# A change to a kernel

A Trainium2 kernel in raw Bass. Each change is traced through the code before it is run; then its result is given, and at the end why.

## The inputs

From the reference program:

~~~python
D_MODEL = 1024
BATCH = 1
SEQ = 1024
DEPTH = 1
DEC_BATCH = 8
DEC_SEQ = 1
PAST_LEN = 1024
PAGE_SIZE = 128
DIL_GROUPS = ((128, 1), (512, 4), (2048, 16))
N_GROUPS = len(DIL_GROUPS)
HEADS_PER_GROUP = 4
ATT_HEADS = N_GROUPS * HEADS_PER_GROUP
ATT_HEAD_DIM = 64
ATT_WIDTH = ATT_HEADS * ATT_HEAD_DIM
ATT_OUT_WIDTH = HEADS_PER_GROUP * ATT_HEAD_DIM
ALIBI_EXP = 8.0
DN_HEADS = 4
DN_HEAD_DIM = 128
DN_WIDTH = DN_HEADS * DN_HEAD_DIM
DN_CONV = 4
DN_CHUNK = 64
DT_MIN = 1e-3
DT_MAX = 1e-1
D_FF = 2816
FFN_CONV = 3
DEEPNORM_ALPHA = (2 * DEPTH) ** 0.25
DEEPNORM_BETA = (8 * DEPTH) ** -0.25
LN_EPS = 1e-5
RMS_EPS = 1e-6
OFF_DN_QKV = 3 * ATT_WIDTH
OFF_DN_Z = OFF_DN_QKV + 3 * DN_WIDTH
OFF_DN_BETA = OFF_DN_Z + DN_WIDTH
OFF_DN_A = OFF_DN_BETA + DN_HEADS
OFF_GATE = OFF_DN_A + DN_HEADS
IN_WIDTH = OFF_GATE + 2 * D_MODEL
kernel_name = 'hybrid_dilated_attn_gated_deltanet_convffn_deepnorm_step'
~~~

The reference program's inputs, by name, type and shape:

~~~text
x_prompt: float32 [1, 1024, 1024]
x_sample: float32 [8, 1, 1024]
cache_kv_w128: float32 [1, 8, 128, 2, 4, 64]
cache_kv_w512: float32 [1, 8, 512, 2, 4, 64]
cache_kv_w2048: float32 [1, 8, 1024, 2, 4, 64]
state_dn_conv: float32 [1, 8, 3, 1536]
state_dn_S: float32 [1, 8, 4, 128, 128]
state_ffn_conv: float32 [1, 8, 2, 2816]
w_in: float32 [1, 1024, 6408]
w_dn_conv: float32 [1, 4, 1536]
dn_a_log: float32 [1, 4]
dn_dt_bias: float32 [1, 4]
dn_onorm_w: float32 [1, 128]
w_att_out: float32 [1, 256, 1024]
w_dn_out: float32 [1, 512, 1024]
w_o: float32 [1, 1024, 1024]
ln1_g: float32 [1, 1024]
ln1_b: float32 [1, 1024]
w_up: float32 [1, 1024, 5632]
w_ffn_conv: float32 [1, 3, 2816]
b_ffn_conv: float32 [1, 2816]
w_down: float32 [1, 2816, 1024]
ln2_g: float32 [1, 1024]
ln2_b: float32 [1, 1024]
~~~

## The kernel

This version passes the check below. Parts that the changes do not touch are left out, as marked.

~~~python
import numpy as np
import concourse.bass as bass
from concourse import mybir
from collections import namedtuple
from contextlib import ExitStack
F32 = mybir.dt.float32
F32R = mybir.dt.float32r
ALU = mybir.AluOpType
ACT = mybir.ActivationFunctionType
AX = mybir.AxisListType
P = 128
D_MODEL, SEQ, SAMPLES = 1024, 1024, 8
# ... lines 13 to 16 left out
DN_H, DN_D = 4, 128
# ... lines 18 to 23 left out
OFF_Z = OFF_DN + 3 * DN_H * DN_D
OFF_BA = OFF_Z + DN_H * DN_D
# ... lines 26 to 37 left out
TILES = SEQ // P
# ... lines 39 to 69 left out
HB = P // 2
QB = HB // 2
D_TRI, D_NEG, D_ONE, D_LEV, D_IDQ, D_END = np.cumsum([0, P, P, P, 5 * QB, QB]).tolist()
Later = namedtuple("Later", "sem spent")
def third(j):
    return slice(j * TW, (j + 1) * TW)
def build(nc, I, O):
    ctx = ExitStack()
    with ctx:
        def sem(name):
            return ctx.enter_context(nc.semaphore(name))
        def held(stack, name, shape, dt=F32):
            return stack.enter_context(nc.sbuf_tensor(name, shape, dt))
# ... lines 83 to 98 left out
        ident = cst[:, C_ID:C_ID + P]
# ... lines 100 to 127 left out
        with middle:
# ... lines 129 to 159 left out
            part = ExitStack()
            with part:
                abuf = held(part, "abuf", [P, 3, 4, 66])
                amx = held(part, "amx", [P, 8, 4])
                ao = held(part, "ao", [P, 4, 64])
                of = held(part, "of", [P, 4, P])
                ATm = held(part, "ATm", [P, 2, 4 * P])
                us, XT, S = (held(part, n, [P, 4 * P]) for n in ("us", "XT", "S"))
                Xw, Loff, Yw = (held(part, n, [P, 4, HB]) for n in ("Xw", "Loff", "Yw"))
                LTq, XTq, Lo32, X, Y = (held(part, n, [P, 4, QB]) for n in ("LTq", "XTq", "Lo32", "X", "Y"))
                Lb = [held(part, f"Lb{n}", [P, 4, QB]) for n in range(2)]
                gT = held(part, "gT", [DN_H * TILES, P])
                qkt = held(part, "qkt", [P, 8, P])
                four = lambda ap: ap.rearrange("p (h k) -> p h k", h=4)
                XTf = four(XT[:])
            part = ExitStack()
            with part:
                sS = held(part, "sS", [P, DN_H, SAMPLES, P])
                sin = held(part, "sin", [P, 16, SAMPLES])
                s64 = held(part, "s64", [P, 8, 64])
# ... lines 180 to 185 stand in the diff
            with ExitStack() as zone:
                hf = held(zone, "hf", [P, KT, TOK])
            hl = held(late, "hl", [P, KT, TOK], F32R)
            ab = held(late, "ab", [P, 2 + TOK])
            cc = held(late, "cc", [P, TOK])
            gl = held(late, "gl", [P, TOK])
            fstate = held(late, "fstate", [P, FT, SAMPLES, 2])
# ... lines 193 to 204 left out
        with ExitStack() as part:
            dwh = held(part, "dwh", [P, KT - 1, PIECES[-1] * P], F32R)
            dwl = held(part, "dwl", [P, KT - 1, PIECES[-1] * P], F32R)
            dws = held(part, "dws", [P, KT - 3, PIECES[-1] * P])
        U = ctx.enter_context(nc.psum_tensor("U", [P, 3, 512], F32))
        B34 = ctx.enter_context(nc.psum_tensor("B34", [P, 2, 512], F32))
        B56 = ctx.enter_context(nc.psum_tensor("B56", [P, 2, 512], F32))
        B7 = ctx.enter_context(nc.psum_tensor("B7", [P, 512], F32))
# ... lines 213 to 233 left out
        small_step = sem("small_step")
# ... lines 235 to 247 left out
        ds_in, ds_pe, ds_act, ds_dve, ds_scaled, ds_prod, ds_new, ds_o = (
            sem(n) for n in ("ds_in", "ds_pe", "ds_act", "ds_dve", "ds_scaled", "ds_prod", "ds_new", "ds_o"))
        half_set = sem("half_set")
        v_turned_out, v_spread, half_merged = sem("v_turned_out"), sem("v_spread"), sem("half_merged")
# ... lines 252 to 262 left out
        x_turned, y_done, y_taken, z_done, x_added, zt_done = (
            sem("x_turned"), sem("y_done"), sem("y_taken"), sem("z_done"), sem("x_added"), sem("zt_done"))
        ks_done, r_ready, qs_taken, u_done, u_taken, od_done, o_ready, s_ready = (
            sem("ks_done"), sem("r_ready"), sem("qs_taken"), sem("u_done"), sem("u_taken"), sem("od_done"),
            sem("o_ready"), sem("s_ready"))
        o_squared, o_summed, o_rooted, on_ready, on_done, of_ready, of_high, of_low = (
            sem("o_squared"), sem("o_summed"), sem("o_rooted"), sem("on_ready"), sem("on_done"), sem("of_ready"),
            sem("of_high"), sem("of_low"))
        ae_ready, ae_exp, ao_ready, ao_done, ao_high, ao_low = (
            sem("ae_ready"), sem("ae_exp"), sem("ao_ready"), sem("ao_done"), sem("ao_high"), sem("ao_low"))
        gate_stored, dn_step, shifted, state_stored = (
            [sem("gate_stored0"), sem("gate_stored1")], sem("dn_step"), sem("shifted"), sem("state_stored"))
# ... lines 275 to 280 stand in the diff
        s_sum, s_low_dve, w_sum, evicted, q_step = (
            Later(s, TILES) for s in (decay_weighted, at_ready, r_ready, o_summed, on_ready))
        quad_in, hid_out, res_saved = (Later(s, 16 * TILES) for s in (kq_in, v_in, dn_in))
        res_back = [Later(s, 16 * TILES) for s in (z_in, att_in, g_in)]
        hid_in = [Later(s, n) for s, n in ((dcst_in, 16), (ds_in, 16), (values_in, 80), (samp_in, 112), (kv_stored, 48), (squared, 2 * TILES))]
        def since(eng, s, n):
            eng.wait_ge(s.sem, n + s.spent)
# ... lines 288 to 308 left out
            def link(self, ins):
                self.n += 1
                ins.then_inc(self.s, 1)
                self.eng.wait_ge(self.s, self.base + self.n)
# ... lines 313 to 346 left out
        LO, HI = slice(0, HB), slice(HB, P)
        QUARTER = [slice(n * QB, (n + 1) * QB) for n in range(4)]
        def quarter_blocks(which=range(4)):
            for h in range(DN_H):
                for n in which:
                    yield h, n, QUARTER[n], slice(h * QB, (h + 1) * QB)
        QUARTERS = 18
        LEVELS = 6
        class Beside:
# ... lines 356 to 358 left out
            def run(self, n):
                end = min(self.c + n, QUARTERS * self.units)
                for c in range(self.c, end):
                    x, q = c // QUARTERS, c % QUARTERS
                    if q == 0:
                        self.start_unit(self.u + x, (self.par + x) % 2)
                    self.quarter(self.u + x, (self.par + x) % 2, q // 6, q % 6)
                self.c = end
            def rest(self):
                self.run(QUARTERS * self.units)
# ... lines 369 to 380 left out
        HALF_STATE = SAMPLES // 2 * P
# ... lines 382 to 404 left out
        def two(q):
            return slice(2 * q, 2 * q + 2)
        LN_BANKS = ((B34[:, 0, :], B34[:, 1, :]), (B56[:, 0, :], B56[:, 1, :]), (B34[:, 0, :], B34[:, 1, :]))
# ... lines 408 to 418 left out
        BANK_X, BANK_Y, BANK_Z = B34[:, :, 0:TQ], B56[:, :, 0:TQ], U[:, 0:2, 0:TQ]
        flat = lambda t: t.rearrange("p k t -> p (k t)")
        fp = lambda t: t.bitcast(F32)
        halves = (slice(0, TH), slice(TH, TOK))
        ks_of = (slice(0, KH), slice(KH, KT))
# ... lines 424 to 428 left out
        def place(p):
            n = SLOT[p]
            if n < 4:
                c = slice(n % 2 * KH * P, (n % 2 + 1) * KH * P)
# ... lines 433 to 450 left out
        def _(sp):
# ... lines 452 to 470 left out
            def turned_out(f, par):
                sp.wait_ge(rows_turned, f + 1)
                for q in range(4):
                    dst = tok_scr[bass.ds(f, 1)].squeeze(0).rearrange("(n t) (q e) -> q t n e", t=QB, e=QB)[q]
                    sp.dma_start(dst, pre[QUARTER[q], par, 3:3 + SEQ].rearrange("t (n e) -> t n e", e=QB)).then_inc(
# ... lines 476 to 586 left out
            for h in range(DN_H):
                sp.dma_start(sS[:, h], I["sS"][:, h]).then_inc(state_in[h], 16)
# ... lines 589 to 597 left out
            sp.dma_start(v_scr, vrow[:]).then_inc(v_out.sem, 16)
# ... lines 599 to 606 left out
            def state_out(h):
                sp.wait_ge(ds_new, 2 * h + 2)
                sp.dma_start(O["sS"][:, h], sS[:, h]).then_inc(state_stored, 16)
# ... lines 610 to 699 left out
        def _(pool):
# ... lines 701 to 743 left out
            def key_values(h):
                pool.wait_ge(v_spread, 16)
                pool.wait_ge(ds_dve, 2)
# ... lines 747 to 800 left out
        def _(pe):
# ... lines 802 to 913 left out
            for n in range(18):
                dst = (B34, B56, B7)[n // 8]
                dst = dst[0:SAMPLES, n % 8 // 4, n % 4 * P:(n % 4 + 1) * P] if n < 16 else \
                    B7[0:SAMPLES, (n - 16) * P:(n - 15) * P]
                ins = nc.tensor.matmul(dst, qkv[:, n, SEQ:TOK], ident, start=True, stop=True)
            step(ins)
            beside.run(S_FILLS[0])
            pe.wait_ge(samp_act, 2)
            for n in range(3):
                ins = nc.tensor.matmul(B34[:, n // 2, n % 2 * 256:n % 2 * 256 + 256], cst[0:SAMPLES, C_R:C_FOLD],
                                       sq[:, n, 0, :], start=True, stop=True)
            step(ins)
            beside.run(S_FILLS[1])
# ... lines 927 to 931 left out
            nc.tensor.matmul(B56[0:DN_H * TILES, 0, 0:P], gall.rearrange("p t h -> p (t h)"), tri, start=True,
                             stop=True).then_inc(cf_pe, 1)
            beside.run(S_FILLS[2])
            pe.wait_ge(g_turned, 1)
            pe.wait_ge(samp_dve, 1)
            nc.tensor.matmul(B7[0:4, 0:P], sm[:, 0, :], ident, start=True, stop=True)
            ins = nc.tensor.matmul(B7[0:4, P:P + SAMPLES], sm[0:SAMPLES, 1, :], ident[0:SAMPLES, 0:SAMPLES],
# ... lines 939 to 941 left out
            step(nc.tensor.matmul(B34[0:SAMPLES, 0, 0:4], sm[0:4, 4:6, :].rearrange("p a c -> p (a c)"),
                                  ident[0:4, 0:4], start=True, stop=True))
            pe.wait_ge(samp_dve, 3)
            step(nc.tensor.matmul(B56[:, 0, 0:4], cst[0:SAMPLES, C_R:C_FOLD], sm[0:SAMPLES, 6, :],
                                  start=True, stop=True))
            beside.run(S_FILLS[3])
# ... lines 948 to 951 left out
            for n in range(3):
                nc.tensor.matmul(B7[0:SAMPLES, 0:256], ident[0:SAMPLES, 0:SAMPLES], self_p[:, n, :], start=False,
                                 stop=n == 2)
            nc.tensor.matmul(B7[0:SAMPLES, 256:260], rt[:], sm[:, 7, :], start=True, stop=False)
            for n in range(3):
                ins = nc.tensor.matmul(B7[0:SAMPLES, 256:260], ident[0:SAMPLES, 0:SAMPLES], self_s[:, n, :],
                                       start=False, stop=n == 2)
            step(ins)
            beside.run(S_FILLS[4])
            pe.wait_ge(samp_dve, 5)
            for n in range(2):
                ins = nc.tensor.matmul(B34[:, 1, n * SAMPLES:(n + 1) * SAMPLES], o8[:, n * P:(n + 1) * P],
                                       ident[0:SAMPLES, 0:SAMPLES], start=True, stop=True)
            step(ins)
            beside.rest()
            heads = [(h, slice(h * P, (h + 1) * P)) for h in range(DN_H)]
            def turned(t):
                pe.wait_ge(on_ready, t + 1)
                for h, c in heads:
                    ins = nc.tensor.transpose(B7[:, c], of[:, h, :], ident)
                ins.then_inc(on_done, 1)
            def state_read(t):
# ... lines 974 to 979 left out
                for h, c in heads:
                    nc.tensor.matmul(B34[:, 0, c], dqk[:, t % 2, 4 + h, :], S[:, c], start=True, stop=True)
                for h, c in heads:
                    ins = nc.tensor.matmul(B34[:, 1, c], dqk[:, t % 2, h, :], S[:, c], start=True, stop=True)
                ins.then_inc(ks_done, 1)
            def updates(t):
# ... lines 986 to 988 left out
                for h, c in heads:
                    ins = nc.tensor.matmul(B34[:, 0, c], XT[:, c], us[:, c], start=True, stop=True)
                ins.then_inc(u_done, 1)
            def outputs(t):
# ... lines 993 to 995 left out
                for h, c in heads:
                    nc.tensor.matmul(B34[:, 1, c], ATm[:, t % 2, c], us[:, c], start=True, stop=True)
                for h, c in heads:
                    ins = nc.tensor.matmul(B34[:, 0, c], kd[:, t % 2, h, :], us[:, c], start=True, stop=True)
                ins.then_inc(od_done, 1)
            for i, u, units in tiles():
# ... lines 1002 to 1006 left out
                if i == TILES:
                    state_read(TILES - 1)
                    beside.run(5)
                    updates(TILES - 1)
                    beside.run(3)
# ... lines 1012 to 1015 left out
                beside.run(f_keys)
# ... lines 1017 to 1019 left out
                for h, c in heads:
                    nc.tensor.matmul(B34[:, 0, c], dqk[:, i % 2, 4 + h, :], dqk[:, i % 2, 4 + h, :], start=True, stop=True)
                    ins = nc.tensor.matmul(B34[:, 1, c], dqk[:, i % 2, 4 + h, :], dqk[:, i % 2, h, :], start=True,
                                           stop=True)
                ins.then_inc(front_done, 1)
                beside.run(f_mask)
                beside.run(f_x)
                for lv in range(LEVELS):
                    if lv == 0:
                        pe.wait_ge(x_turned, i + 1)
# ... lines 1030 to 1032 left out
                    if lv < LEVELS - 2:
                        for h, n, r, c in quarter_blocks():
                            ins = nc.tensor.matmul(B56[r, 1, c], Lb[(lv + 1) % 2][r, h, :], X[r, h, :], start=True,
                                                   stop=True)
                    elif lv == LEVELS - 2:
                        for h, n, r, c in quarter_blocks((0, 2)):
                            ins = nc.tensor.matmul(B56[QUARTER[n + 1], 1, c], Lo32[r, h, :], X[r, h, :], start=True,
                                                   stop=True)
                    else:
                        pe.wait_ge(xt_diag, i * 2 + 1)
                        for h in range(DN_H):
                            ins = nc.tensor.matmul(B56[HI, 1, h * HB:(h + 1) * HB], Loff[LO, h, :], Xw[LO, h, :],
                                                   start=True, stop=True)
                    ins.then_inc(y_done, 1)
                    if i > 0 and lv in (1, 3, 4):
                        if lv == 1:
                            beside.run(f_level[lv])
                        (state_read, updates, outputs)[lv // 2 if lv < 4 else 2](i - 1)
                    if lv == 5:
                        beside.run(f_level[lv])
                        pe.wait_ge(ao_ready, i + 1)
                        pe.wait_ge(s_ready, i + 1)
                        for n in range(2):
                            ins = nc.tensor.transpose(B34[:, 0, n * P:(n + 1) * P], ao[:].rearrange(
                                "p h e -> p (h e)")[:, n * P:(n + 1) * P], ident)
                        ins.then_inc(ao_done, 1)
                    if lv not in (1, 5) or i == 0 and lv == 1:
                        beside.run(f_level[lv] + (2 if i == 0 and lv in (1, 3, 4) else 0))
# ... lines 1061 to 1067 left out
                    elif lv == LEVELS - 2:
                        for h, n, r, c in quarter_blocks((1,)):
                            ins = nc.tensor.matmul(B56[r, 0, c], XTq[r, h, :], Y[r, h, :], start=True, stop=True)
                        ins.then_inc(z_done, 1)
                        for h, n, r, c in quarter_blocks((1, 3)):
                            ins = nc.tensor.matmul(B7[QUARTER[n - 1], c], Y[r, h, :], XTq[r, h, :], start=True, stop=True)
# ... lines 1074 to 1078 left out
                    beside.run(f_scan[lv])
                beside.rest()
            beside = Beside(U_BRANCH - BESIDE_SAMPLES, (U_BRANCH - BESIDE_SAMPLES) % 2, BESIDE_SAMPLES, quarter, start_unit)
            beside.run(14)
            pe.wait_ge(of_low, TILES)
            pe.wait_ge(ds_dve, 1)
            nc.tensor.matmul(B34[:, 0, 0:64], dcst[0:SAMPLES, D_ONE:D_ONE + P],
                             sdiag[:].rearrange("s x b h -> s (x b h)"), start=True, stop=True).then_inc(ds_pe, 1)
            beside.run(3)
            pe.wait_ge(ds_act, 2)
            one = dcst[:, D_ONE:D_ONE + 1]
            nc.tensor.matmul(B34[0:64, 1, 0:1], s64[:, 0, :], one, start=True, stop=True).then_inc(ds_pe, 1)
            beside.run(3)
            pe.wait_ge(rs_ready, 1)
            nc.tensor.matmul(B34[:, 1, 64:128], s64[0:64, 1, 0:1].to_broadcast([64, P]), ident[0:64, 0:64], start=True,
                             stop=True).then_inc(ds_pe, 1)
# ... lines 1095 to 1113 stand in the diff
            beside.rest()
            dbank = (B34[:, 0, :], B34[:, 1, :], B56[:, 0, :])
            def branch(f, par, skip_wait):
                u = f + U_BRANCH
                pe.wait_ge(w_lo, u + 1)
                for j in range(THIRDS):
                    if not skip_wait:
# ... lines 1121 to 1144 left out
            def ln_spread(ln, j):
                pe.wait_ge(ln_root, ln * THIRDS + j + 1)
                for w in range(SPOTS):
                    ins = nc.tensor.matmul(spread[j][1][:, w * SPOT:(w + 1) * SPOT],
                                           lst[0:SPOT, j, 8 + w:9 + w].to_broadcast([SPOT, P]), ident[0:SPOT, 0:SPOT],
# ... lines 1150 to 1189 left out
            def first_tile():
                pe.wait_ge(w_lo, U_FFN + 1)
                for j in range(THIRDS):
# ... lines 1193 to 1196 left out
                    for q in range(PAIRS):
                        pe.wait_ge(h_low, j * PAIRS + q + 1)
                        ffn_slice(OPEN_A[j], 0, j, slice(2 * q, 2 * q + 2), q == 0, q == PAIRS - 1)
# ... lines 1200 to 1204 left out
                    ffn_slice(OPEN_B[j], 1, j, slice(0, 2), last=False)
                    if j == 0:
                        ln_stats(0, 2)
                    ffn_slice(OPEN_B[j], 1, j, slice(2, KT), first=False)
# ... lines 1209 to 1223 left out
            def quad_product(w, p):
                weight_low(pe, w, p)
                (wa, wb), (xa, xb), bank = place(p), LEFT[p], INTO[p]
                for q in range(2):
                    for k in range(KH):
                        c, t = slice(k * P, (k + 1) * P), slice(q * TQ, (q + 1) * TQ)
# ... lines 1230 to 1257 left out
            for n, f0, u0, before, x in pieces():
                if f0 + n == FT:
                    break
                if f0 == 0:
                    pe.wait_ge(w_lo, u0 + 1)
                    parts = [(0, (2,)), (1, (2,)), (0, (0, 1)), (1, (0, 1))] + [(n, range(THIRDS)) for n in range(2, KT)]
                    for n, js in parts:
                        k = HID_ORDER[n]
                        since(pe, hid_low_dve, n + 1)
                        c = slice(k * P, (k + 1) * P)
# ... lines 1268 to 1285 left out
            for j, f, s in last_slices():
# ... lines 1287 to 1290 left out
                for k in ks:
                    c = slice(k * P, (k + 1) * P)
# ... lines 1293 to 1301 left out
        def _(act):
# ... lines 1303 to 1306 left out
            def high(u, par):
                act.wait_ge(w_in[par], (u - par) * 8 + 16)
                after(act, slice_done, u * 3 - 3)
                nc.scalar.activation(wh[:, par, :], stage[:, par, :], ACT.Copy).then_inc(w_hi, 1)
            def take(u, j, dst):
                act.wait_ge(slice_done, u * 3 + (j + 1))
                nc.scalar.activation(dst, U[:, j, 0:TW], ACT.Copy).then_inc(taken, 1)
            high(0, 0)
            for i, (a, b) in enumerate(X_PIECES):
                act.wait_ge(x_in[i], 16)
                for k in range(a, b):
                    nc.scalar.activation(xh[:, k, :], xraw[:, k, :], ACT.Copy).then_inc(x_hi, 1)
                if i == 0:
                    act.wait_ge(wba_in, 16)
                    nc.scalar.activation(wbr[:, :, 0:8], wba[:], ACT.Copy).then_inc(wba_split, 1)
# ... lines 1322 to 1338 left out
            for b, par, g, n, prev, kind in blocks_of(act, next_bias):
# ... lines 1340 to 1354 left out
                nc.scalar.activation(vtok[:, par, :], B7[:, 0:256], ACT.Copy).then_inc(v_taken, 1)
# ... lines 1356 to 1366 left out
                if parts == 2:
                    src, dst = B56[:, :, :], pts[:].rearrange("p (a c) k -> p a (c k)", a=2)
                else:
                    src = B56[:].rearrange("p a (c t k) -> p a c t k", t=2, k=P)[:, :, :, 0, :]
                    dst = pts[:].rearrange("p (a c t) k -> p a c t k", a=2, t=2)[:, :, :, 0, :]
                nc.scalar.activation(dst, src, ACT.Copy).then_inc(pt_taken, 1)
# ... lines 1373 to 1399 left out
            nc.scalar.activation(flat[:, 0:1024], B34[0:SAMPLES, :, :], ACT.Copy)
            nc.scalar.activation(flat[:, 1024:2048], B56[0:SAMPLES, :, :], ACT.Copy)
            nc.scalar.activation(flat[:, 2048:2304], B7[0:SAMPLES, 0:256], ACT.Copy).then_inc(samp_act, 1)
            act.wait_ge(samp_act, 1)
            nc.scalar.activation(sq[:, :, 0, :], sq[:, :, 0, :], ACT.Copy, scale=HD ** -0.5).then_inc(samp_act, 1)
            beside.run(S_FILLS[0])
            act.wait_ge(samp_pe, 2)
            nc.scalar.activation(qb[:, 0:2, :], B34[:, 0, :], ACT.Copy)
            nc.scalar.activation(qb[:, 2, :], B34[:, 1, 0:256], ACT.Copy).then_inc(samp_act, 1)
            beside.run(S_FILLS[1])
            act.wait_ge(cf_pe, 1)
            nc.scalar.activation(gT[:], B56[0:DN_H * TILES, 0, 0:P], ACT.Copy).then_inc(g_turned, 1)
# ... lines 1412 to 1415 left out
            nc.scalar.activation(onh[:], cst[:, C_ON:C_ON + 1], ACT.Copy, scale=0.5).then_inc(cf_act, 1)
            beside.run(S_FILLS[2])
# ... lines 1418 to 1432 left out
            beside.run(S_FILLS[3])
            act.wait_ge(cf_dve, 2)
            decay_of(0)
            beside.run(S_FILLS[4])
            act.wait_ge(samp_pe, 7)
            osp = B34[:, 1, 0:2 * SAMPLES].rearrange("p (n b) -> p n b", n=2)
            nc.scalar.activation(oh[:, 0:2, SEQ:TOK], osp, ACT.Copy).then_inc(ao_high, 1)
# ... lines 1440 to 1442 left out
            def decayed_out(t):
                act.wait_ge(ks_done, t + 1)
                after(act, of_low, t)
                for h in range(DN_H):
                    ins = nc.scalar.activation(of[:, h, :], B34[:, 1, h * P:(h + 1) * P], ACT.Identity, bias=0.0,
                                               scale=cf[:, 1, t * DN_H + h:t * DN_H + h + 1])
                ins.then_inc(qs_taken, 1)
            def update_of(t):
                act.wait_ge(u_done, t + 1)
                nc.scalar.activation(us[:], B34[:, 0, :], ACT.Copy, scale=-1.0).then_inc(u_taken, 1)
# ... lines 1453 to 1468 left out
            def out_high(t):
                act.wait_ge(of_ready, t + 1)
                nc.scalar.activation(oh[:, 2:6, t * P:(t + 1) * P], of[:], ACT.Copy).then_inc(of_high, 1)
# ... lines 1472 to 1476 left out
            for i, u, units in tiles():
# ... lines 1478 to 1480 left out
                if i == TILES:
                    out_high(TILES - 2)
                    decayed_out(TILES - 1)
                    beside.run(5)
                    update_of(TILES - 1)
                    beside.run(3)
# ... lines 1487 to 1492 left out
                beside.run(f_keys)
                beside.run(f_mask)
                beside.run(f_x)
                for lv in range(LEVELS):
                    act.wait_ge(y_done, i * LEVELS + (lv + 1))
                    if lv < LEVELS - 1:
                        nc.scalar.activation(Y[:], four(B56[:, 1, 0:4 * QB]), ACT.Copy).then_inc(y_taken, 1)
                    else:
                        nc.scalar.activation(Yw[HI], four(B56[HI, 1, 0:4 * HB]), ACT.Copy).then_inc(y_taken, 1)
                    if lv == LEVELS - 2:
# ... lines 1503 to 1505 left out
                        for n in range(2):
                            nc.scalar.activation(Xw[QUARTER[n], :, n * QB:(n + 1) * QB], X[QUARTER[n]], ACT.Copy)
                        for n in (2, 3):
                            ins = nc.scalar.activation(XTf[QUARTER[n], :, n * QB:(n + 1) * QB], XTq[QUARTER[n]], ACT.Copy)
                        ins.then_inc(xt_diag, 1)
                        for n in (0, 1):
                            ins = nc.scalar.activation(XTf[QUARTER[n], :, n * QB:(n + 1) * QB], XTq[QUARTER[n]], ACT.Copy)
# ... lines 1513 to 1517 left out
                    beside.run(f_level[lv] + (2 if i == 0 and lv in (1, 3, 4) else 0))
# ... lines 1519 to 1521 left out
                    beside.run(f_scan[lv])
# ... lines 1523 to 1533 left out
                nc.scalar.activation(oh[:, 0:2, i * P:(i + 1) * P], B34[:, 0, 0:256].rearrange(
                    "p (n k) -> p n k", n=2), ACT.Copy).then_inc(ao_high, 1)
                if i + 1 < TILES:
                    squares(i + 1)
                beside.rest()
            beside = Beside(U_BRANCH - BESIDE_SAMPLES, (U_BRANCH - BESIDE_SAMPLES) % 2, BESIDE_SAMPLES, quarter, start_unit)
            beside.run(11)
            nc.scalar.activation(babuf[0:SAMPLES, 6, TILES, :], babuf[0:SAMPLES, 1, TILES, :], ACT.Exp).then_inc(
                ds_act, 1)
# ... lines 1543 to 1553 stand in the diff
            def merge_high(f):
                for j in range(THIRDS):
                    act.wait_ge(merged, f * 3 + (j + 1))
# ... lines 1557 to 1563 stand in the diff
                ins.then_inc(ds_scaled, 1)
            for f, par, _ in peeled(0, KT):
                high(f + (U_BRANCH + 1), 1 - par)
                if f < DN_H:
                    decay_states(f)
                merge_high(f)
            def square(f, j, s, count):
# ... lines 1571 to 1573 left out
            def affine(ln, j, q):
# ... lines 1575 to 1580 left out
                if ln == 0:
                    act.wait_ge(ln_aff, j * PAIRS + q + 1)
                    act.wait_ge(slice_done, MIX_SLICE + 2 * KT + 4 + 2 * j)
                    nc.scalar.activation(hh[:, two(q), third(j)], acc[:, two(q), third(j)], ACT.Copy).then_inc(h_high, 1)
            def mix_high(f):
                act.wait_ge(w_in[f % 2], (U_MIX + f - f % 2) * 8 + 16)
                nc.scalar.activation(mix_weights(f)[0], by_k(stage[:, f % 2, :]), ACT.Copy).then_inc(w_hi, 1)
            def ffn_high(n):
                act.wait_ge(w_in[n], U_FFN * 8 + 16)
                act.wait_ge(slice_done, MIX_SLICE + 2 * KT + n + 1)
                nc.scalar.activation(wh[:, n, :], stage[:, n, :], ACT.Copy).then_inc(w_hi, 1)
# ... lines 1592 to 1603 left out
            def open_copy(j):
                act.wait_ge(slice_done, U_FFN * 3 + 2 * j + 1)
                nc.scalar.activation(ab[:, 2 + j * TW:2 + (j + 1) * TW], OPEN_A[j], ACT.Copy).then_inc(a_taken, 1)
# ... lines 1607 to 1614 left out
            def plain_copy(j):
                act.wait_ge(slice_done, (U_FFN + 2) * 3 + (j + 1))
                nc.scalar.activation(ab[:, 2 + j * TW:2 + (j + 1) * TW], U[:, j, 0:TW], ACT.Copy).then_inc(a_taken, 1)
            def s_highs(n, i):
                since(act, s_sum, n)
                nc.scalar.activation(s_of(xh, i), s_of(xf, i), ACT.Copy).then_inc(s_high.sem, 1)
            def quad_high(w, p):
# ... lines 1622 to 1633 left out
                nc.scalar.activation(place(p)[0], SOURCE[p][0], ACT.Copy).then_inc(q_high.sem, 1)
            def hidden_high(xs, k):
                nc.scalar.activation(xs[0][:, k, :], xs[2][:, k, :], ACT.Copy).then_inc(hid_high.sem, 1)
            def p1_copy(w):
                since(act, p_done, w * PRODUCTS + 1)
                since(act, evicted, w * EVICTS - 5)
                nc.scalar.activation(p1[:], BANK_X, ACT.Copy).then_inc(p1_taken.sem, 1)
# ... lines 1641 to 1672 left out
            for x in range(2):
                act.wait_ge(w_in[x], (U_DOWN * 8) + 16)
                since(act, p_done, FINAL * PRODUCTS + 2 + 3 * x)
                nc.scalar.activation(wh[:, x, :], stage[:, x, :], ACT.Copy).then_inc(w_hi, 1)
# ... lines 1677 to 1694 left out
            for u in range(U_LAST + 1, U_QUAD):
# ... lines 1696 to 1701 left out
                nc.scalar.activation(dwh[:, n, :], src, ACT.Copy).then_inc(w_hi, 1)
# ... lines 1703 to 1712 left out
        def _(dve):
# ... lines 1714 to 1725 left out
            for j in range(THIRDS):
                src = (B34[0:16, 0, 0:TW], B34[0:16, 1, 0:TW], B56[0:16, 0, 0:TW])[j]
# ... lines 1728 to 1736 left out
            st = Steps(dve, small_step)
            dve.wait_ge(ba_raw, 1)
            dve.wait_ge(consts_in, 16 * N_CONSTS)
            st.link(nc.vector.tensor_tensor(babuf[:, 1], babuf[:, 1], bac[:, 1, :].unsqueeze(1).to_broadcast(
# ... lines 1741 to 1745 left out
            st.link(nc.vector.tensor_scalar(babuf[:, 0], babuf[:, 2], 0.5, 0.5, ALU.mult, ALU.add))
            dve.wait_ge(ba_dve, 1)
            st.link(nc.vector.tensor_scalar(babuf[:, 1], babuf[:, 1], 0.0, None, ALU.max))
            dve.wait_ge(ba_act, 4)
            st.link(nc.vector.tensor_tensor(babuf[:, 1], babuf[:, 1], babuf[:, 5], ALU.add))
# ... lines 1751 to 1863 left out
            st.link(nc.vector.tensor_tensor(ssc[:], ssc[:], sm[:, 8, :].unsqueeze(1).to_broadcast([P, SK, 4]),
                                            ALU.subtract))
            st.link(nc.vector.tensor_tensor(self_s[:], self_s[:], sm[0:SAMPLES, 6, :].unsqueeze(1).to_broadcast(
                [SAMPLES, 3, 4]), ALU.subtract))
            assert st.n == SMALL_S
            dve.wait_ge(samp_act, 4)
            dve.wait_ge(values_in, 16 * 5)
            st.link(nc.vector.tensor_reduce(sm[:, 7, :], ssc[:].rearrange("p k h -> p h k"), AX.X, ALU.add))
            for n, (t, m) in enumerate(CACHED):
                v = sixteen(vals[:, t:t + m])
                st.link(nc.vector.tensor_tensor(v, v, wide(scores(t, m), HD), ALU.mult))
                st.link(nc.vector.tensor_reduce(og[:, n, :], vals[:, t:t + m].rearrange("p t j e -> p e t j"), AX.XY,
# ... lines 1876 to 1881 left out
            st.link(nc.vector.reciprocal(sm[0:SAMPLES, 9, :], B7[0:SAMPLES, 256:260]))
# ... lines 1883 to 1886 left out
            nc.vector.tensor_tensor(ol[:, 0:2, SEQ:TOK], B34[:, 1, 0:2 * SAMPLES].rearrange("p (n b) -> p n b", n=2),
# ... lines 1888 to 1897 left out
            LT4, AT4, ON4 = (heads4(x) for x in (B34[:, 0, :], B34[:, 1, :], B7[:, :]))
            fourth = lambda c: dcst[:, c:c + QB].unsqueeze(1).to_broadcast([P, DN_H, QB])
            lev = lambda n: fourth(D_LEV + n * QB)
            small = lambda n: rn[:, n, :]
            def coefs(t):
                th = slice(t * DN_H, (t + 1) * DN_H)
# ... lines 1904 to 1911 left out
            def query_norms(t):
                dve.wait_ge(squared, t * 2 + 2)
                dn.link(nc.vector.tensor_reduce(small(5), qkt[:, 0:4, :], AX.X, ALU.add))
                dn.link(nc.vector.tensor_scalar(small(6 + t % 2), small(5), 4.0 * DN_D * RMS_EPS,
                                                4.0 * DN_D * RMS_EPS * RMS_EPS, ALU.mult, ALU.add))
            def masks(t):
# ... lines 1918 to 1925 left out
                for r in QUARTER:
# ... lines 1927 to 1932 left out
                nc.vector.transpose(X[:].rearrange("p h k -> p (h k)"), XTq[:].rearrange("p h k -> p (h k)")).then_inc(
                    x_turned, 1)
                for n in (0, 2):
                    r, c = QUARTER[n], QUARTER[n + 1]
# ... lines 1937 to 1940 left out
            def residual(t):
                eg = coefs(t)[1]
                dve.wait_ge(ks_done, t + 1)
# ... lines 1944 to 1946 left out
            def decayed_state(t):
                dve.wait_ge(ks_done, t + 1)
                dn.link(nc.vector.tensor_tensor(heads4(S[:]), heads4(S[:]), per_head(coefs(t)[2]), ALU.mult))
            def new_state(t):
                dve.wait_ge(od_done, t + 1)
                nc.vector.tensor_tensor(S[:], S[:], B34[:, 0, :], ALU.add).then_inc(s_ready, 1)
                dve.wait_ge(qs_taken, t + 1)
                nc.vector.tensor_tensor(of[:], of[:], AT4, ALU.add).then_inc(o_ready, 1)
            def out_norms(t):
                dve.wait_ge(o_squared, t + 1)
                dn.link(nc.vector.tensor_reduce(small(8), sqq[:], AX.X, ALU.add))
                nc.vector.scalar_tensor_tensor(small(9), small(8), 1.0 / DN_D, small(6 + t % 2), ALU.mult, ALU.add).then_inc(
# ... lines 1959 to 1971 left out
            for i, _, _ in tiles():
# ... lines 1973 to 1987 left out
                for lv in range(LEVELS):
# ... lines 1989 to 1993 left out
                    if lv == LEVELS - 2:
                        dve.wait_ge(z_done, i + 1)
                        r = QUARTER[1]
                        nc.vector.tensor_copy(Xw[r, :, 0:QB], four(B56[r, 0, 0:4 * QB])).then_inc(x_added, 1)
                    dve.wait_ge(zt_done, i * LEVELS + (lv + 1))
                    if lv < LEVELS - 2:
                        nc.vector.tensor_tensor(XTq[:], XTq[:], four(B7[:, 0:4 * QB]), ALU.add).then_inc(xt_ready, 1)
# ... lines 2001 to 2003 left out
                    elif lv == LEVELS - 2:
                        after(dve, u_done, i)
                        for n in (0, 2):
                            r = QUARTER[n]
                            ins = nc.vector.tensor_copy(XTf[r, :, (n + 1) * QB:(n + 2) * QB], four(B7[r, 0:4 * QB]))
# ... lines 2009 to 2043 left out
                dve.wait_ge(ao_high, i + 2)
                nc.vector.tensor_tensor(ol[:, 0:2, i * P:(i + 1) * P], B34[:, 0, 0:256].rearrange(
                    "p (n k) -> p n k", n=2), oh[:, 0:2, i * P:(i + 1) * P].bitcast(F32), ALU.subtract).then_inc(ao_low, 1)
                if i + 1 < TILES:
                    key_norms(i + 1)
            dve.wait_ge(of_low, TILES)
            dve.wait_ge(ds_in, 16)
# ... lines 2051 to 2056 stand in the diff
            nc.vector.tensor_scalar(s64[0:64, 1, 0:1], B34[0:64, 1, 0:1], RMS_EPS, None, ALU.add).then_inc(ss_ready, 1)
            st.link(nc.vector.tensor_scalar(s64[:, 3, :].rearrange("p (x h b) -> p x b h", x=2, h=DN_H),
                                            B34[:, 0, 0:64].rearrange("p (x b h) -> p x b h", x=2, h=DN_H), 1.0, None,
                                            ALU.mult))
            dve.wait_ge(ds_pe, 3)
# ... lines 2062 to 2077 stand in the diff
            dve.wait_ge(ds_o, 1)
            dve.wait_ge(ds_pe, 4)
            nc.vector.tensor_scalar(s64[0:32, 1, 1:2], B7[0:32, 128:129], 1.0 / DN_D, RMS_EPS, ALU.mult, ALU.add).then_inc(
# ... lines 2081 to 2087 stand in the diff
            dve.wait_ge(of_high, TILES + 1)
            nc.vector.tensor_tensor(ol[:, 2:6, SEQ:TOK], sof[:], oh[:, 2:6, SEQ:TOK].bitcast(F32),
                                    ALU.subtract).then_inc(of_low, 1)
            dbank = (B34[:, 0, :], B34[:, 1, :], B56[:, 0, :])
            for par in (0, 1):
                dve.wait_ge(gate_stored[par], 16 * TILES)
            dve.wait_ge(of_low, TILES + 1)
            def new_states(h, half):
                since(dve, k_spread, h + 1)
                dve.wait_ge(ds_scaled, h + 1)
                state = sS[:, h, half * (SAMPLES // 2):(half + 1) * (SAMPLES // 2), :].rearrange("p b c -> p (b c)")
                part = (2 * h + half) * HALF_STATE
                nc.vector.tensor_tensor(state, state, v_wide[:, part:part + HALF_STATE], ALU.add).then_inc(ds_new, 1)
            for f, par, i in peeled(0, KT):
# ... lines 2102 to 2115 left out
                for j in range(THIRDS):
                    dve.wait_ge(m_high, f * 3 + (j + 1))
                    x = (slice(None), bass.ds(f, 1), third(j))
# ... lines 2119 to 2180 left out
            def conv_part(st, w3, a, w):
                st.link(nc.vector.tensor_scalar(cc[:, a:a + w], ab[:, a + 2:a + 2 + w], w3[2], None, ALU.mult))
                for k in (1, 0):
                    st.link(nc.vector.scalar_tensor_tensor(cc[:, a:a + w], ab[:, a + k:a + k + w], w3[k], cc[:, a:a + w],
                                                           ALU.mult, ALU.add))
            def conv_samples(st, F, w3):
                state = lambda i: fstate[:, bass.ds(F, 1), :, i].squeeze(1)
                st.link(nc.vector.tensor_scalar(cc[:, SEQ:TOK], ab[:, SEQ + 2:TOK + 2], w3[2], None, ALU.mult))
                st.link(nc.vector.scalar_tensor_tensor(cc[:, SEQ:TOK], state(1), w3[1], cc[:, SEQ:TOK], ALU.mult, ALU.add))
                nc.vector.tensor_scalar(ftails[:, bass.ds(F, 1), :].squeeze(1), ab[:, SEQ:SEQ + 10], 1.0, None, ALU.mult)
                st.link(nc.vector.scalar_tensor_tensor(cc[:, SEQ:TOK], state(0), w3[0], cc[:, SEQ:TOK], ALU.mult, ALU.add))
# ... lines 2192 to 2498 left out
    ins = {name[3:]: nc.dram_tensor(name, a.shape, mybir.dt.from_np(a.dtype), kind="ExternalInput").ap()
           for name, a in arrays.items()}
# ... lines 2501 to 2505 left out
~~~

## The check

Each version is built for the chip and then run in the instruction-level simulator with its race detector on. The run must end, and the outputs must be finite and agree with the reference within bounds. A version can fail by a data race, a semaphore race, a deadlock, NaN or inf, wrong values, a read of memory that it has not written, or a refusal by the build. The simulator fills memory that was never written with NaN and refuses most reads of bytes that still belong to an earlier tile. The race detector takes semaphore waits and drains, with what follows from them, as order. Queue order serves between TensorE's matmuls and transposes, except in the row-tile case below; on another engine it does not order a compute instruction's write after an earlier compute instruction's read, whatever the distance. It also counts as data races, when nothing orders them, two engines on one PSUM bank and 32-partition quadrant, reads included; two matmuls from different row tiles of one tiling mode into one bank and quadrant; and two Pool instructions in which different Q7 cores both read or both write the same 16 partitions, the cores being counted from each operand's start partition. A wait on an engine's compute instruction covers its earlier compute instructions. Most reads of SBUF or PSUM bytes last written under another tensor's name are refused, padding included.

## Change 1, to the kernel above

~~~diff
--- before.py
+++ after.py
@@ -180,6 +180,8 @@
                 vrow = held(part, "vrow", [DN_H * SAMPLES, P])
                 sdiag = held(part, "sdiag", [SAMPLES, 2, SAMPLES, DN_H])
                 sof = held(part, "sof", [P, DN_H, SAMPLES])
+                pairs_qk = held(part, "pairs_qk", [P, 48, 2])
+                reads = held(part, "reads", [P, 2, 512])
         late = ExitStack()
         with late:
             hh = held(late, "hh", [P, KT, TOK], F32R)
@@ -275,6 +277,7 @@
         v_ready, v_rows, v_out = Later(u_taken, TILES), Later(on_done, TILES), Later(decay_sum, TILES)
         k_spread, x_first = Later(decay_exp, TILES), Later(o_squared, TILES)
         p_done = Later(front_done, TILES)
+        rows_read, rows_kept = Later(ks_done, TILES), Later(x_turned, TILES)
         q_high, p1_taken, s_high = (Later(s, TILES) for s in (kd_ready, vp_ready, qs_taken))
         hid_high, hid_low_dve = (Later(s, TILES + 1) for s in (of_high, of_ready))
         q_low, first_low, hid_low_pool = Later(k_rooted, TILES), Later(o_rooted, TILES), Later(rs_ready, 2)
@@ -1095,19 +1098,28 @@
             beside.run(3)
             pe.wait_ge(ds_dve, 2)
             nc.tensor.matmul(B7[:, 64:96], dcst[:, D_ONE:D_ONE + P], s64[:, 4, 0:32], start=True, stop=True)
-            both = s64[:, 2, :].rearrange("p (x c) -> p c x", x=2)
             for h in range(DN_H):
                 pe.wait_ge(state_in[h], 32)
-                for b in range(SAMPLES):
-                    col = h * SAMPLES + b
-                    ins = nc.tensor.matmul(B7[:, 2 * col:2 * col + 2], sS[:, h, b, :], both[:, col, :], start=True, stop=True)
+            for b in range(SAMPLES):
+                for h in range(DN_H):
+                    col, r = h * SAMPLES + b, QUARTER[h]
+                    ins = nc.tensor.matmul(B34[r, b // 4, b % 4 * P:(b % 4 + 1) * P],
+                                           pairs_qk[:, col:col + 16, :].rearrange("p c x -> p (c x)"), sS[:, h, b, :],
+                                           start=True, stop=True)
+            ins.then_inc(rows_read.sem, 1)
+            beside.run(3)
+            since(pe, rows_kept, 2)
+            for b in range(SAMPLES):
+                c = slice(b % 4 * P, (b % 4 + 1) * P)
+                ins = nc.tensor.transpose(B56[:, b // 4, c], reads[:, b // 4, c], ident)
             ins.then_inc(ds_prod, 1)
-            beside.run(4)
+            beside.run(3)
             since(pe, v_ready, 1)
-            nc.tensor.transpose(B56[0:32, 1, 0:P], s64[:, 6, 0:32], ident).then_inc(v_turned_out, 1)
+            nc.tensor.transpose(B7[0:32, 256:256 + P], s64[:, 6, 0:32], ident).then_inc(v_turned_out, 1)
+            beside.run(2)
             pe.wait_ge(ds_act, 3)
             nc.tensor.matmul(B7[0:32, 128:129], s64[:, 0, 0:32], one, start=True, stop=True).then_inc(ds_pe, 1)
-            beside.run(4)
+            beside.run(3)
             pe.wait_ge(rs_ready, 2)
             nc.tensor.matmul(B7[:, 160:192], s64[0:32, 1, 1:2].to_broadcast([32, P]), ident[0:32, 0:32], start=True,
                              stop=True).then_inc(ds_pe, 1)
@@ -1543,11 +1555,14 @@
             act.wait_ge(ds_in, 16)
             nc.scalar.activation(s64[:, 0, :], sin[:, 0:8, :].rearrange("p h b -> p (h b)"), ACT.Square,
                                  scale=0.5).then_inc(ds_act, 1)
-            beside.run(14)
+            beside.run(12)
+            since(act, rows_read, 1)
+            nc.scalar.activation(reads[:, 0, :], B34[:, 0, :], ACT.Copy).then_inc(rows_kept.sem, 1)
+            beside.run(6)
             act.wait_ge(ds_o, 1)
             nc.scalar.activation(s64[:, 0, 0:32], s64[:, 6, 32:64], ACT.Square).then_inc(ds_act, 1)
             act.wait_ge(v_turned_out, 1)
-            nc.scalar.activation(vrow[:], B56[0:32, 1, 0:P], ACT.Copy).then_inc(v_rows.sem, 1)
+            nc.scalar.activation(vrow[:], B7[0:32, 256:256 + P], ACT.Copy).then_inc(v_rows.sem, 1)
             beside.rest()
             act.wait_ge(of_ready, TILES + 1)
             nc.scalar.activation(oh[:, 2:6, SEQ:TOK], sof[:], ACT.Copy).then_inc(of_high, 1)
@@ -1557,7 +1572,7 @@
                     nc.scalar.activation(xh[:, bass.ds(f, 1), third(j)].squeeze(1), cc[:, third(j)], ACT.Copy,
                                          scale=0.5).then_inc(m_high, 1)
             def decay_states(h):
-                act.wait_ge(ds_prod, 1)
+                since(act, rows_read, 1)
                 for b in range(SAMPLES):
                     col, state = h * SAMPLES + b, sS[:, h, b, :]
                     ins = nc.scalar.activation(state, state, ACT.Copy, scale=s64[:, 3, 32 + col:33 + col])
@@ -2051,6 +2066,7 @@
             dve.wait_ge(ds_act, 2)
             by_b = lambda ap: ap.unsqueeze(1).to_broadcast([SAMPLES, SAMPLES, DN_H])
             eye8 = ident[0:SAMPLES, 0:SAMPLES].unsqueeze(2).to_broadcast([SAMPLES, SAMPLES, DN_H])
+            nc.vector.memset(pairs_qk[:, 32:48, :], 0.0)
             nc.vector.tensor_tensor(sdiag[:, 0], eye8, by_b(babuf[0:SAMPLES, 0, TILES, :]), ALU.mult)
             nc.vector.tensor_tensor(sdiag[:, 1], eye8, by_b(babuf[0:SAMPLES, 6, TILES, :]), ALU.mult).then_inc(ds_dve, 1)
             dve.wait_ge(ds_pe, 2)
@@ -2062,16 +2078,20 @@
             qk = sin[:, 0:8, :].rearrange("p h b -> p (h b)")
             st.link(nc.vector.scalar_tensor_tensor(s64[:, 2, :], qk, 0.5, B34[:, 1, 64:128], ALU.mult, ALU.mult))
             nc.vector.tensor_scalar(s64[:, 5, 0:32], sin[:, 8:12, :].rearrange("p h b -> p (h b)"), 0.5, None, ALU.mult)
-            st.link(nc.vector.tensor_scalar(s64[:, 2, 0:32], s64[:, 2, 0:32], DN_D ** -0.5, None, ALU.mult))
-            nc.vector.tensor_tensor(s64[:, 4, 0:32], s64[:, 2, 0:32], s64[:, 2, 32:64], ALU.mult).then_inc(ds_dve, 1)
+            st.link(nc.vector.tensor_scalar(pairs_qk[:, 0:32, 0], s64[:, 2, 0:32], DN_D ** -0.5, None, ALU.mult))
+            nc.vector.tensor_copy(pairs_qk[:, 0:32, 1], s64[:, 2, 32:64])
+            nc.vector.tensor_tensor(s64[:, 4, 0:32], pairs_qk[:, 0:32, 0], s64[:, 2, 32:64], ALU.mult).then_inc(ds_dve, 1)
             dve.wait_ge(ds_dve, 2)
+            since(dve, rows_read, 1)
+            nc.vector.tensor_copy(reads[:, 1, :], B34[:, 1, :]).then_inc(rows_kept.sem, 1)
             dve.wait_ge(ds_prod, 1)
-            read = B7[:, 0:64].rearrange("p (c x) -> p x c", x=2)
+            hb = lambda ap: ap.rearrange("p (h b) -> p h b", h=DN_H)
+            read = B56[:].rearrange("p t c -> p (t c)").rearrange("p (b h r) -> p r h b", h=DN_H, r=QB)
             strength, decay = s64[:, 3, 0:32], s64[:, 3, 32:64]
-            st.link(nc.vector.tensor_tensor(s64[:, 4, 32:64], read[:, 1, :], decay, ALU.mult))
+            st.link(nc.vector.tensor_tensor(hb(s64[:, 4, 32:64]), read[:, 1], hb(decay), ALU.mult))
             st.link(nc.vector.tensor_tensor(s64[:, 7, 0:32], s64[:, 5, 0:32], s64[:, 4, 32:64], ALU.subtract))
             nc.vector.tensor_tensor(s64[:, 6, 0:32], s64[:, 7, 0:32], strength, ALU.mult).then_inc(v_ready.sem, 1)
-            st.link(nc.vector.tensor_tensor(s64[:, 7, 32:64], read[:, 0, :], decay, ALU.mult))
+            st.link(nc.vector.tensor_tensor(hb(s64[:, 7, 32:64]), read[:, 0], hb(decay), ALU.mult))
             since(dve, v_ready, 1)
             st.link(nc.vector.tensor_tensor(s64[:, 4, 32:64], B7[:, 64:96], s64[:, 6, 0:32], ALU.mult))
             nc.vector.tensor_tensor(s64[:, 6, 32:64], s64[:, 7, 32:64], s64[:, 4, 32:64], ALU.add).then_inc(ds_o, 1)
@@ -2081,7 +2101,6 @@
                 ss_ready, 1)
             dve.wait_ge(ds_pe, 5)
             st.link(nc.vector.tensor_copy(s64[:, 5, 32:64], B7[:, 160:192]))
-            hb = lambda ap: ap.rearrange("p (h b) -> p h b", h=DN_H)
             st.link(nc.vector.tensor_tensor(sof[:], hb(s64[:, 6, 32:64]), hb(s64[:, 5, 32:64]), ALU.mult))
             nc.vector.scalar_tensor_tensor(sof[:], sof[:], onh[:], sin[:, 12:16, :], ALU.mult, ALU.mult).then_inc(
                 of_ready, 1)
~~~

### Trace

1. The diff, hunk by hunk.
 - `pairs_qk` [P,48,2] and `reads` [P,2,512] join the sample `part`.
 - `rows_read` continues `ks_done`, and `rows_kept` continues `x_turned`, both after TILES.
 - PE: 32 state matmuls move from B7 to B34. Eight transposes go to B56. The value turn moves from B56 bank 1 to `B7[0:32, 256:384]`. Several `beside.run` counts change.
 - ACT: it copies B34 bank 0 to `reads[:, 0]`, `vrow` reads B7, and its `beside.run` counts change.
 - ACT `decay_states` waits on `rows_read`, not `ds_prod`.
 - DVE: a memset of `pairs_qk[:, 32:48]`, writes of 0:32, a copy of B34 bank 1 to `reads[:, 1]`, and `read` taken from B56. `hb` is defined earlier.

2. Space and first writes. The new names take 384 + 4096 = 4480 bytes. Summing the printed tensors of this part: sS 16384, sin 512, s64 2048, vrow 512, sdiag 256, sof 128, together 19840, so 24320 with the additions. The sibling part that starts with `abuf` sums to 27872, so the printed pair of scopes grows no larger. A whole total cannot be formed. Is every byte of `pairs_qk` written before PE reads it? The memset covers 32:48; `pairs_qk[:, 0:32, 0]` and `[:, 0:32, 1]` cover the rest. All precede `ds_dve` 2, for which PE waits. The widest slice is col 31, 31:47, within 48. Closed.

3. State matmuls. For b=0,h=0: col 0, output `B34[0:32, 0, 0:128]`. For b=3,h=2: col 19, `B34[64:96, 0, 384:512]`. For b=7,h=3: col 31, `B34[96:128, 1, 384:512]`. K is 128 and M is 32, output starts 0/32/64/96, each write inside one bank. Do four column tiles in one bank collide? The Trainium skill's page on PSUM says different column tiles may use the same bank on disjoint partitions; only different row tiles may not, and K=128 leaves one row tile. Groups are single matmuls with `start=True`, so cleared written-bits do no harm.

4. Are earlier readers of B34 finished? DVE reads `B34[0:64, 1, 0:1]`, `B34[:, 0, 0:64]` and `B34[:, 1, 64:128]` before incrementing `ds_dve` to 2, and PE waits for 2. Closed.

5. Copies out. `rows_read` reaches 1 above its base after all 32 matmuls. ACT reads bank 0 and DVE reads bank 1, so they are apart. Each increments `rows_kept` once, and PE waits for 2, the sum of both, so neither increment can stand in for the other. The transposes read `reads`, written in full on 128 partitions: [P,512] from each engine. Closed.

6. Layout. Transpose b puts partition 32h+r at column 128b+32h+r of flat B56. `"p (b h r) -> p r h b"` with r=32 recovers that. Row 0 is x=0, the scaled query, and row 1 is the key. Sample b=7, h=3, r=1 is flat column 993, bank 1 column 481. The old code used x=1 for the decayed key read and x=0 for the query, and the new one does too. `hb` of `decay` is (h b), matching column h*8+b. Values agree.

7. `decay_states` now overwrites `sS` after `rows_read`. The state matmuls are the only printed PE readers of `sS` here, and all are covered by that increment. Closed.

8. Progress. PE runs 14+3+3=20 quarters before the reads, then 3 more to 23 before blocking on `rows_kept`. ACT runs 11+12=23 before `rows_read`, so PE can reach the same count. Next ACT reaches 29 before `ds_o`, while PE reaches 23+3+2=28 before `ds_act` 3. Index 28 is q=10 of unit 1, in the middle of its second third (q 6 to 11), so no third ends there. The body of `quarter` is left out; the printed counts show no cycle.

9. The moved value turn. PE:
 `since(pe, v_ready, 1)` then `nc.tensor.transpose(B7[0:32, 256:256 + P], s64[:, 6, 0:32], ident)`.
 Which other engine touches B7 at that time? DVE, after incrementing `v_ready`, runs the product of `read[:, 0]` and then
 `since(dve, v_ready, 1)` and `tensor_tensor(s64[:, 4, 32:64], B7[:, 64:96], s64[:, 6, 0:32], ALU.mult)`.
 That read covers partitions 0:128 of bank B7, quadrant 0 included. The PE write covers partitions 0:32 of the same bank. Columns 64:96 and 256:384 are disjoint, but the skill's PSUM page says collision goes by bank and quadrant, not by address.

10. Is there any order between those two? From the DVE read towards PE: the next increment after the read is `ds_o`, and PE's transpose does not wait for it or for anything ACT sends after it. From PE towards the DVE read: `v_turned_out` is awaited by ACT only among the printed lines, and DVE awaits just `v_ready` and its own `small_step`. `v_ready` releases both sides. Both accesses follow it with no edge between them. In the old code the transpose wrote B56 bank 1, so this pair did not share a bank. The conflict stands.

11. Further uses of B7. ACT increments `ds_act` to 3 with the square, then waits for `v_turned_out` and reads `B7[0:32, 256:384]`. PE, on `ds_act` 3, writes `B7[0:32, 128:129]`. The square precedes the `vrow` read, so that wait does not cover the read: a second unordered pair in bank B7, quadrant 0. Then DVE, on `ds_pe` 4, reads `B7[0:32, 128:129]`, also with no edge to the ACT read. The later PE write to `B7[:, 160:192]` waits on `rs_ready` 2, from DVE, and again covers nothing of ACT's read.

12. Weighing. Operands, layout, first writes and the printed semaphore continuations hold. The move of the value turn into B7 leaves at least three unordered bank sharings, the earliest being PE's transpose against DVE's `B7[:, 64:96]` read. A detector that goes by waits should meet this on every schedule. The forecast is a data race by PSUM bank conflict.

Verdict before the run: it fails with a data race (chance of passing: 4 in 100).

### Result

The version failed with a data race.

~~~text
PsumBankConflict: PSUM bank conflict (core 0): DVE READ(B7) and the earlier PE WRITE(B7) both use PSUM bank 7, partitions 0-31, and nothing orders them: the earlier instruction is PE instruction #5702 and engine DVE is only synchronized with PE instructions through #5689.
Prior Instruction I-6404 :  PE Matmult wait:S[u_taken]>=9 out=[dt.float32@B7_set+256:[[512, 32], [1, 128]]] in=[dt.float32@cst_set:[[434, 128], [1, 128]], dt.float32@s64_set+384:[[512, 128], [1, 32]]] start_tensor_calc=True stop_tensor_calc=True is_transpose=True tile_size=(128, 32) tile_position=(0, 0)  update:S[v_turned_out]++1
Current Instruction I-13174 : DVE TensorTensor wait:S[u_taken]>=9 out=[dt.float32@s64_set+288:[[512, 128], [1, 32]]] in=[dt.float32@B7_set+64:[[512, 128], [1, 32]], dt.float32@s64_set+384:[[512, 128], [1, 32]]] op=AluOpType.mult  update:S[small_step]++1
~~~

## Trying a fix

Steps 9 and 10 name this pair: PE #5702, writing `B7_set+256`, and DVE's read of `B7_set+64`, both released by `u_taken>=9`; DVE is synchronized only through #5689. Step 11's unordered `vrow` read of B7 is mended too.

~~~diff
--- before.py
+++ after.py
@@ -1119,4 +1119,5 @@
             beside.run(2)
             pe.wait_ge(ds_act, 3)
+            since(pe, v_rows, 1)
             nc.tensor.matmul(B7[0:32, 128:129], s64[:, 0, 0:32], one, start=True, stop=True).then_inc(ds_pe, 1)
             beside.run(3)
@@ -2089,4 +2090,5 @@
             read = B56[:].rearrange("p t c -> p (t c)").rearrange("p (b h r) -> p r h b", h=DN_H, r=QB)
             strength, decay = s64[:, 3, 0:32], s64[:, 3, 32:64]
+            nc.vector.tensor_copy(s64[:, 4, 0:32], B7[:, 64:96])
             st.link(nc.vector.tensor_tensor(hb(s64[:, 4, 32:64]), read[:, 1], hb(decay), ALU.mult))
             st.link(nc.vector.tensor_tensor(s64[:, 7, 0:32], s64[:, 5, 0:32], s64[:, 4, 32:64], ALU.subtract))
@@ -2094,5 +2096,5 @@
             st.link(nc.vector.tensor_tensor(hb(s64[:, 7, 32:64]), read[:, 0], hb(decay), ALU.mult))
             since(dve, v_ready, 1)
-            st.link(nc.vector.tensor_tensor(s64[:, 4, 32:64], B7[:, 64:96], s64[:, 6, 0:32], ALU.mult))
+            st.link(nc.vector.tensor_tensor(s64[:, 4, 32:64], s64[:, 4, 0:32], s64[:, 6, 0:32], ALU.mult))
             nc.vector.tensor_tensor(s64[:, 6, 32:64], s64[:, 7, 32:64], s64[:, 4, 32:64], ALU.add).then_inc(ds_o, 1)
             dve.wait_ge(ds_o, 1)
~~~

DVE now empties `B7[:, 64:96]` before `v_ready`, which PE's transpose awaits. `ds_prod` has released `s64[:, 4, 0:32]`, and the following links order the copy without changing `small_step`. Waiting for `v_rows` puts ACT's B7 read before PE's next write; ACT needs only the earlier `v_turned_out`, so no printed cycle arises. The remaining risk is a hidden second fault, likely in left-out `beside` lines or in tensors that share the space. Chance of passing: 85 in 100.

The patched version passed the check.

The run confirms that the added order closes the reported pair, and the version was not run on a chip. It cures the fault. DVE spends one more copy, and PE's `B7[0:32, 128:129]` matmul no longer overlaps ACT's `vrow` copy. The `v_rows` wait was not run alone, so only step 11's reading argues for it. The forecast's remark on `beside` guessed at left-out lines.

## Why change 1 failed

The deciding rule, from the check and the Trainium skill's PSUM page, goes by bank and 32-partition quadrant, so disjoint columns do not help. Before the change the value turn wrote B56 bank 1, apart from DVE's and PE's small B7 accesses.

A chip could be harmed too: that page says a collision raises `PSUM_COLLISION` and colliding reads mostly return wrong data. Whether the two overlap in time on a chip is not run.

The trace in hindsight. The trace's forecast was right, by the real cause: steps 9 and 10 decided it. Step 8 is false in "PE runs 14+3+3=20 quarters before the reads, then 3 more to 23" and "23+3+2=28": the diff's first PE context line is another `beside.run(3)`, so the counts are 23, 26 and 31. Its "no third ends there" falls with them: index 29, which PE now runs before `ds_act` 3, is q=11, the end of the second third. The patched version keeps these counts and ends, which settles the progress doubt in the simulator; step 8 itself rested on the left-out body of `quarter`. Step 11 also says wrongly that `rs_ready` 2 comes from DVE: DVE's printed line increments `ss_ready`, and what increments `rs_ready` is in left-out lines. Step 11's further pairs on B7 are not in the message. The patched version orders them with the `v_rows` wait, so no run showed them on their own.

To carry over. When a PSUM result moves to another bank, list every access to the new bank by other engines between the same semaphore values, by quadrant and not by column. When a wait is meant to protect a read, check that the increment it waits for comes after that read.
